# A change to a kernel

A Trainium2 kernel in raw Bass. Each change is traced through the code before it is run; then its result is given, and at the end why.

## The inputs

From the reference program:

~~~python
D_MODEL = 1024
BATCH = 1
SEQ = 256
DEPTH = 2
PLE_DIM = 256
N_MIXERS = 2
D_FF = 2816
FFN_HALF = 0.5
MLA_HEADS = 16
MLA_Q_RANK = 512
MLA_KV_RANK = 256
MLA_NOPE = 64
MLA_ROPE = 32
MLA_V = 64
ROPE_THETA = 10000.0
FOX_HEADS = 16
FOX_HEAD_DIM = 64
Q_BLOCK = 128
EPS = 1e-6
N_MLA_LAYERS = (DEPTH + N_MIXERS - 1) // N_MIXERS
N_FOX_LAYERS = DEPTH // N_MIXERS
DEPTH_2 = 1
BRANCH_W = D_MODEL // 2
POOL_WINDOWS = (2, 4, 8, 16)
N_POOL_GROUPS = len(POOL_WINDOWS)
POOL_GROUP_W = BRANCH_W // N_POOL_GROUPS
DILATED_GROUPS = ((128, 1), (512, 4), (2048, 16))
N_ATT_GROUPS = len(DILATED_GROUPS)
HEAD_DIM = 64
HEADS_PER_GROUP = BRANCH_W // HEAD_DIM
N_ATT_HEADS = N_ATT_GROUPS * HEADS_PER_GROUP
QKV_W = N_ATT_HEADS * HEAD_DIM
NUM_BUCKETS = 32
MAX_DISTANCE = 1024
IN_W = 2 * BRANCH_W + 3 * QKV_W + BRANCH_W + 2 * D_MODEL
RMS_EPS = 1e-6
NEG_INF = -1e30
_drawn_inputs = setup_inputs
def setup_inputs(seed=0):
    out = dict(first_inputs(seed))
    for name, value in second_inputs(seed + 1).items():
        if name != "x":
            out[name + "_2"] = value
    return out
def setup_inputs(seed=0):
    import zlib
    import numpy as np
    out = dict(_drawn_inputs(seed))
    spreads = {}
    factors = {'mla_g_q_lat': 3.292,
     'mla_g_qn': 3.404,
     'mla_g_kn': 3.43,
     'fox_g_qn': 3.068,
     'fox_g_kn': 2.706,
     'norm_gain_2': 3.971,
     'b_gate_2': 28.701,
     'rel_bias_2': 4.641,
     'pool_scale_2': 3.137}
    for name, (base, spread) in spreads.items():
        noise = np.random.default_rng([zlib.crc32(name.encode()), seed]).standard_normal(out[name].shape)
        drawn = base * np.exp(spread * noise) if base else spread * noise
        out[name] = __import__('jax').numpy.asarray(drawn.astype(out[name].dtype))
    for name, factor in factors.items():
        out[name] = (out[name] * factor).astype(out[name].dtype)
    return out
~~~

## The kernel

This version passes the check below. Parts that the changes do not touch are left out, as marked.

~~~python
from contextlib import ExitStack
import numpy as np
import concourse.bass as bass
from concourse import mybir
F32 = mybir.dt.float32
F32R = mybir.dt.float32r
BF16 = mybir.dt.bfloat16
I32 = mybir.dt.int32
ALU = mybir.AluOpType
ACT = mybir.ActivationFunctionType
AX = mybir.AxisListType.X
P = 128
S = 256
NT = S // P
D = 1024
DK = D // P
FF = 2816
FCH = FF // 256
PLE = 256
H = 16
QR, KVR, ROPE, NOPE = 512, 256, 32, 64
DQ = NOPE + ROPE
LAT = QR + KVR + ROPE
HD = 64
# ... lines 25 to 27 left out
RING = 4
GC = 2048
# ... lines 30 to 40 left out
RES, RUN = 4, 64
# ... lines 42 to 49 left out
def plan():
# ... lines 51 to 67 left out
    at = {}
    for name, kind in order:
        at[name] = (g, q, tuple(f), tuple(r))
# ... lines 71 to 75 left out
PLAN, NGROUPS = plan()
def heads_at():
    before = {"mla": (1, 1, 1, 0), "fox": (0, 0, 0, 3), "b2": (0, 0, 0, 2)}
    return {n: tuple([a + b for a, b in zip(PLAN[n][x], before[n])] for x in (2, 3)) for n in before}
HEADS = heads_at()
TABLE_AT = (2, 4, 6)
S_FILL = 10
OT_READS = tuple(HEADS["mla"][1][b] + H for b in range(4))
# ... lines 84 to 102 left out
def build(nc, I, out):
    with ExitStack() as ctx:
        def sem(name):
            return ctx.enter_context(nc.semaphore(name))
# ... lines 107 to 113 left out
        raw = sb("raw", [P, RING, GC])
        wh = sb("wh", [P, RING, GC], F32R)
        wl = sb("wl", [P, RING, GC], F32R)
        h = sb("h", [P, NT, D])
        hn = sb("hn", [P, NT, D])
        x_at = top[0]
        xh = sb("xh", [P, DK, S], F32R)
        xl = sb("xl", [P, DK, S], F32R)
# ... lines 122 to 124 left out
        identb = sb("identb", [P, P], BF16)
        nidentb = sb("nidentb", [P, P], BF16)
        causal = sb("causal", [P, 2 * P], BF16)
# ... lines 128 to 136 left out
        kss = sb("kss", [P, NT])
        hss = sb("hss", [P, 4, H])
# ... lines 139 to 146 left out
        def region():
            at = [0]
            def x(name, shape, dt=F32, offset=None):
                n = int(np.prod(shape[1:])) * (2 if dt == BF16 else 4)
                o = at[0] if offset is None else offset
                at[0] = max(at[0], o + (n + 31) // 32 * 32)
                return nc.alloc_sbuf_tensor_at(name, list(shape), dt, offset=XB + o)
# ... lines 154 to 163 left out
        gate = x("gate", [P, NT, D])
# ... lines 165 to 167 left out
        vn = x("vn", [P, NT, H * HD])
        lat = x("lat", [P, NT, QR + KVR])
        o_l = NT * (H * DQ * 2 + H * HD + QR + KVR) * 4
        lh = x("lh", [P, 6, S], F32R)
        ll = x("ll", [P, 6, S], F32R)
        qkT = x("qkT", [P, 2, 2 * S], offset=o_l)
        probs = x("probs", [P, 2, 3 * P])
        pT = x("pT", [P, 2, 3 * P])
        sqb = x("sqb", [P, 2, H * DQ], offset=o_l + 12 * 1024)
        rt = x("rt", [P, 4, H, 16])
        kpe = x("kpe", [P, NT, ROPE])
        kpr = x("kpr", [P, NT, ROPE])
        x = region()
        x("below", [P, 1], offset=2 * (2 * FCH * S * 4) + 2 * (2 * NT * 256 * 4) - 32)
# ... lines 182 to 243 left out
        acc_t = ctx.enter_context(nc.psum_tensor("acc", [P, NT, 2, 512], F32))
        M = ctx.enter_context(nc.psum_tensor("misc", [P, 4, 512], F32))
# ... lines 246 to 249 left out
        def acc(q, t):
            return acc_t[:, t, q % 2, :]
# ... lines 252 to 256 left out
        oh_done = sem("oh_done")
        p_in = sem("p_in")
        raw_in = [sem(f"raw_in{i}") for i in range(RING)]
        piece_in = [sem(f"piece_in{i}") for i in range(DK)]
# ... lines 261 to 263 left out
        hi_done = sem("hi_done")
        lo_done = sem("lo_done")
        w_used = sem("w_used")
        acc_ready = sem("acc_ready")
        acc_read = [sem(f"acc_read{i}") for i in range(2)]
        m_ready = [sem(f"m_ready{i}") for i in range(4)]
        m_read = [sem(f"m_read{i}") for i in range(4)]
# ... lines 271 to 276 left out
        ah_done = sem("ah_done")
        gate_done = sem("gate_done")
        lat_sq = sem("lat_sq")
# ... lines 280 to 285 stand in the diff
        heads_ready = sem("heads_ready")
        q_rotated = sem("q_rotated")
        max_done = sem("max_done")
# ... lines 289 to 317 left out
        def tile_ready(eng, q, t, g, i=0, di=0):
            if t == 0 or g is None:
                eng.wait_ge(acc_ready, q + 1 + di * i)
            else:
                eng.wait_ge(w_used, g + 1 + 2 * di * i)
# ... lines 323 to 341 left out
        def _(sp):
# ... lines 343 to 363 left out
            def ffn(name, w_in, w_out):
                g0 = PLAN[name][0]
# ... lines 366 to 426 left out
            for t in range(NT):
                sp.wait_ge(y_done, t + 1)
                for n in range(2):
                    sp.dma_start(by_rest[2 * t + n], hn[RUN * n:RUN * n + RUN, t, :]).then_inc(y_out, 16)
            sp.wait_ge(y_out, 16 * 2 * NT)
        def rows_ready(eng, r, t):
            if r == 0:
                eng.wait_ge(x_in[t], 16)
            elif r in (4, 8):
                eng.wait_ge(h_added, NT * (r // 4 - 1) + t + 1)
            else:
                q = {1: PLAN["f0"][1] + 12, 2: PLAN["mla"][1] + 11 + H, 3: PLAN["f1"][1] + 12,
                     5: PLAN["f2"][1] + 12, 6: PLAN["fox"][1] + 8, 7: PLAN["f3"][1] + 12,
                     9: PLAN["b2"][1] + B2_OUT + 1}[r]
                eng.wait_ge(acc_read[q % 2], acc_reads(q) - 1 + t)
        def x_cols(x, r, k, t):
            if r == 8:
                x = zh if x is xh else zl
                return x[:, k, :].rearrange("p (a t j) -> p a t j", a=RES, t=NT)[:, :, t, :]
            return x[:, k, t * P:(t + 1) * P]
        def turned(r, k, t):
            m = M[:, 2 * t + k % 2, (k // 2) * P:(k // 2 + 1) * P]
# ... lines 449 to 454 stand in the diff
        def _(pe):
            warm = hn[:, 1, 0:320].bitcast(BF16)
# ... lines 457 to 459 left out
            def wait_group(g, i=0):
                pe.wait_ge(lo_done, g - 1 + RING * i)
# ... lines 462 to 464 left out
            def open_tile(q, t):
                if q >= 2:
                    pe.wait_ge(acc_read[q % 2], acc_reads(q - 2) - 1 + t)
            def open_m(b, reads):
                if reads:
                    pe.wait_ge(m_read[b], reads)
# ... lines 471 to 474 left out
            def tall_group(g, q, ah_, al_, k0, kts, n, first, last, x_wait=None):
                s = g % RING
                for k in range(kts):
                    if x_wait:
                        for t in range(NT):
                            x_wait(t, k0 + k)
                    for t in range(NT):
                        mm = products(acc(q, t)[:, 0:n], ah_[:, k0 + k, t * P:(t + 1) * P],
                                      al_[:, k0 + k, t * P:(t + 1) * P],
                                      wh[:, s, k * n:(k + 1) * n], wl[:, s, k * n:(k + 1) * n],
                                      first and k == 0, last and k == kts - 1)
                        if last and t == 0 and k == kts - 1:
                            mm.then_inc(acc_ready, 1)
                mm.then_inc(w_used, 1)
            def wide_tile(g, q, t, ah_, al_, k0, first, last, between=None, x_wait=None):
                s = g % RING
                for k in range(2):
                    if x_wait:
                        x_wait(t, k0 + k)
                    if between and k == 1:
                        between()
                    xa = ah_[:, k0 + k, t * P:(t + 1) * P]
                    xb = al_[:, k0 + k, t * P:(t + 1) * P]
                    st, en = first and k == 0, last and k == 1
                    for n in range(2):
                        r = slice(k * D + n * 512, k * D + (n + 1) * 512)
                        pe.matmul(acc(q + n, t), xa, wh[:, s, r], start=st, stop=False)
                        pe.matmul(acc(q + n, t), xa, wl[:, s, r], start=False, stop=False)
                    for n in range(2):
                        r = slice(k * D + n * 512, k * D + (n + 1) * 512)
                        mm = pe.matmul(acc(q + n, t), xb, wh[:, s, r], start=False, stop=en)
                        if en and t == 0:
                            mm.then_inc(acc_ready, 1)
                if t == NT - 1:
                    mm.then_inc(w_used, 1)
            def wide_first(g, q, ah_, al_):
# ... lines 511 to 519 left out
                mm.then_inc(w_used, 1)
            def wide_stage(g0, q, ah_, al_, kts, k_first=0, x_wait=None, between=None, tiled=False):
                if not tiled:
                    open_acc(q)
                    open_acc(q + 1)
                last = kts // 2 - 1
                for t in range(NT):
                    if tiled:
                        open_tile(q, t)
                        open_tile(q + 1, t)
                    for j in range(last + 1):
                        if t == 0:
                            wait_group(g0 + j)
                        wide_tile(g0 + j, q, t, ah_, al_, k_first + 2 * j, j == 0, j == last,
                                  between if t and j == last else None, x_wait)
            def turn(b, cols, src, rows=P, m=ident):
                return pe.transpose(M[0:rows, b, cols], src, m[:, :])
            def turn_rows(name, t, rows=h, opened=None):
                rd = opened or PLAN[name][3]
                for b in (2 * t, 2 * t + 1):
                    open_m(b, rd[b])
                for k in range(DK):
                    o = (k // 2) * P
                    mm = turn(2 * t + k % 2, slice(o, o + P), rows[:, t, k * P:(k + 1) * P])
                    if k >= DK - 2:
                        mm.then_inc(m_ready[2 * t + k % 2], 1)
            def turn_h(name, r):
                def work():
                    rows_ready(pe, r, 0)
                    turn_rows(name, 0)
                return work
            def x_wait(name):
                rd = PLAN[name][3]
                return lambda t, k: pe.wait_ge(m_read[2 * t + k % 2], rd[2 * t + k % 2] + k // 2 + 1)
            def first_fill(name, r, g, q, n=512):
                ready = x_wait(name)
# ... lines 556 to 568 stand in the diff
                                      xl[:, k, t * P:(t + 1) * P], wh[:, s, c:c + n], wl[:, s, c:c + n],
                                      k == 0, k == DK - 1)
                        if t == 0 and k == DK - 1:
                            mm.then_inc(acc_ready, 1)
                        if t == NT - 1 and k % 4 == 3:
                            mm.then_inc(w_used, 1)
            def ffn(name, nname, r, after, r_after, with_p=None):
                g0, q0, f0, r0 = PLAN[name]
# ... lines 577 to 630 left out
            def heads(ready):
                base = HEADS["mla"][1]
                sq = PLAN["mla"][1] + S_FILL
                def step(i):
# ... lines 635 to 643 left out
                    if 0 <= i - 1 < H:
# ... lines 645 to 648 left out
                        qT, kT = qkT[0:DQ, s, 0:S], qkT[0:DQ, s, S:2 * S]
                        open_acc(sq + j)
                        sc = acc(sq + j, 0)
# ... lines 652 to 658 stand in the diff
                        pe.wait_ge(acc_read[(sq + j) % 2], acc_reads(sq + j))
                        open_m(2, base[2] + j)
                        for n in range(3):
                            mm = turn(2, slice(n * P, (n + 1) * P), probs[:, j % 2, n * P:(n + 1) * P])
                        mm.then_inc(m_ready[2], 1)
                    if 0 <= i - 3 < H:
                        j = i - 3
                        pe.wait_ge(m_read[2], base[2] + j + 1)
                        open_m(3, base[3] + j)
                        blocks = [[(0, 0)], [(1, 0), (2, 1)]]
                        for t in range(NT):
                            for n, (col, kt) in enumerate(blocks[t]):
                                mm = pe.matmul(M[:, 3, t * HD:(t + 1) * HD], pT[:, j % 2, col * P:(col + 1) * P],
                                               vn[:, kt, j * HD:(j + 1) * HD],
# ... lines 673 to 682 stand in the diff
            rows_ready(pe, 0, 0)
            turn_rows("n0", 0)
            ffn("f0", "n0", 0, "n1", 1)
            g, q, f, r = PLAN["mla"]
            first_fill("n1", 1, g, q, LAT - QR)
            def turn_latents(ks, fill):
                pe.wait_ge(acc_read[fill % 2], acc_reads(fill))
                for k in ks:
                    if k % 2 == 0:
                        open_m(k // 2, r[k // 2])
                    for t in range(NT):
                        o = (k % 2) * S + t * P
                        mm = turn(k // 2, slice(o, o + P), lat[:, t, k * P:(k + 1) * P])
# ... lines 696 to 706 stand in the diff
                if c == 0:
                    pe.wait_ge(m_read[2], r[2] + 1)
                for n in range(2):
                    fill = q + MLA_KV_FILL[c] + n
                    open_acc(fill)
                    for t in range(NT):
# ... lines 713 to 716 left out
                        mm.then_inc(acc_ready if t == 0 else (kv_ready, w_used)[n], 1)
                    if c + n == 0:
                        turn_latents(range(4), q + 1)
            for c in range(2):
                keys_values(c)
                for n in (2 * c, 2 * c + 1):
                    open_acc(q + MLA_Q_FILL[n])
                    wait_group(g + MLA_Q[n])
                    tall_group(g + MLA_Q[n], q + MLA_Q_FILL[n], lh, ll, 0, 4, 4 * DQ, True, True,
                               None if n else lambda t, k: pe.wait_ge(m_read[k // 2], r[k // 2] + 1))
            def mla_ready(i):
                if i % 8 == 0:
                    pe.wait_ge(q_rotated, i // 8 + 1)
                    pe.wait_ge(heads_ready, NT * (i // 8 + 1))
# ... lines 731 to 740 stand in the diff
                fr = PLAN["f1" if name == "p0" else "f3"][3][2]
                ready = x_wait(nname)
                def gate_wait(t, k):
                    if t == 0 and k == DK - 2:
                        rows_ready(pe, r, 1)
                        turn_rows(nname, 1)
                    ready(t, k)
                wide_stage(g, q, xh, xl, DK, 0, gate_wait, None, True)
# ... lines 749 to 751 left out
                for t in range(NT):
                    for n in range(2):
# ... lines 754 to 760 left out
                        mm.then_inc(acc_ready if t == 0 else (proj_ready, w_used)[n], 1)
# ... lines 762 to 972 left out
            for c in range(len(B2_CHUNKS)):
# ... lines 974 to 1000 left out
                if c == 10:
# ... lines 1002 to 1009 left out
                    mm.then_inc(acc_ready, 1)
                if c == 11:
# ... lines 1012 to 1018 left out
                    mm.then_inc(acc_ready, 1)
# ... lines 1020 to 1038 left out
            wide_stage(g + 36, q + B2_OUT, zh, zl, DK, 0, merged_wait, None, True)
        @block.scalar
        def _(act):
            act.dma_start(ident[:, :], I["c_mats"][0]).then_inc(ident_in, 16)
            act.dma_start(gains[:, :], I["gains"]).then_inc(gains_in, 16)
            done = [2]
            def raw_at(g):
                return 32 * (g // RING + (g % RING >= 2))
            def piece(k):
                w = slice(512 * (k % 4), 512 * (k % 4) + 512)
                act.wait_ge(piece_in[k], 16)
                act.activation(wh[:, k // 4, w], raw[:, k // 4, w], ACT.Copy).then_inc(piece_hi, 1)
            def split(g, i=0):
                s, n = g % RING, columns(g)
                act.wait_ge(raw_in[s], raw_at(g) + 32 * i)
                if g >= RING:
                    act.wait_ge(w_used, g - RING + 1 + RING * i)
                act.activation(wh[:, s, 0:n], raw[:, s, 0:n], ACT.Copy).then_inc(hi_done, 1)
            def split_half(n):
                g = done[0]
                s, w = g % RING, slice(n * GC // 2, (n + 1) * GC // 2)
                act.wait_ge(raw_in[s], raw_at(g))
                act.wait_ge(w_used, g - RING + 1)
                e = act.activation(wh[:, s, w], raw[:, s, w], ACT.Copy)
                if n:
                    e.then_inc(hi_done, 1)
                    done[0] += 1
            def split_to(n):
# ... lines 1067 to 1072 stand in the diff
                   .then_inc(sq_done, 1)
            def round_x(name, r, t, k):
                f, rd = PLAN[name][2:]
# ... lines 1076 to 1081 left out
                act.activation(x_cols(xh, r, k, t), turned(r, k, t), ACT.Copy,
                               scale=gains[:, c:c + 1]).then_inc(xh_done, 1)
            def norm(name, r, before=None, gate=False):
                for t in range(NT):
                    for k in range(DK):
                        if r + t == 0 and k != 1:
                            piece(max(k - 1, 0))
# ... lines 1089 to 1098 stand in the diff
            def ffn(name, r):
                g0, q0, f0, _ = PLAN[name]
                def silus(c, i=0):
                    q, g = q0 + c, g0 + 2 * c + 1
                    for t in range(NT):
# ... lines 1104 to 1106 left out
                        act.activation(sg[:, c % 2, t, :], acc(q, t)[:, 0:256], ACT.Silu,
                                       scale=rstd[:, t:t + 1]).then_inc(silu_done, 1)
                def round_a(c, i=0):
                    b = c % 2
                    act.wait_ge(m_ready[b], f0[b] + c // 2 + 1 + i)
                    act.activation(ah[:, bass.ds(i * 4 + 2 * c, 2), :],
                                   M[:, b, :].rearrange("p (k n) -> p k n", k=2), ACT.Copy).then_inc(ah_done, 1)
# ... lines 1114 to 1142 left out
            act.wait_ge(m_read[3], PLAN["n1"][3][3])
# ... lines 1144 to 1146 left out
            for t in range(NT):
# ... lines 1148 to 1150 left out
                act.activation(kpr[:, t, :], acc(q, t)[:, KVR:KVR + ROPE], ACT.Square, scale=rstd[:, t:t + 1],
                               accum_out=kss[:, t:t + 1]).then_inc(lat_sq, 1)
            def round_latents(ks):
                for k in ks:
                    act.wait_ge(m_ready[k // 2], f[k // 2] + 1)
                    c = G_QLAT + k
                    act.activation(lh[:, k, :], M[:, k // 2, (k % 2) * S:(k % 2 + 1) * S], ACT.Copy,
                                   scale=gains[:, c:c + 1]).then_inc(lh_done, 1)
# ... lines 1159 to 1180 left out
            def square_queries(c, t):
                w = slice(768 * c, 768 * c + 768)
                q = PLAN["mla"][1]
                for n in (2 * c, 2 * c + 1):
                    fill = q + MLA_Q_FILL[n]
                    act.wait_ge(acc_read[fill % 2], acc_reads(fill))
                act.wait_ge(heads_ss, 2 * NT * c + NT)
                act.activation(sqb[:, t, w], qn[:, t, w], ACT.Square).then_inc(heads_sq, 1)
            def queries(n):
# ... lines 1190 to 1192 left out
                act.activation(qn[:, 0, 384 * n:384 * n + 384], acc(fill, 0)[:, 0:384], ACT.Copy,
                               scale=lrs[:, 0, 0:1]).then_inc(acc_read[fill % 2], 1)
# ... lines 1195 to 1212 left out
            def heads():
                f, _ = HEADS["mla"]
                sq = PLAN["mla"][1] + S_FILL
                def step(i):
                    if i < H:
                        tb, tn = i % 2, i // 2
                        act.wait_ge(m_ready[tb], f[tb] + tn + 1)
                        if i >= 2:
                            act.wait_ge(acc_ready, sq + i - 1)
                        act.activation(qkT[0:DQ, i % 2, 0:S], M[0:DQ, tb, 0:S], ACT.Copy,
                                       scale=headg[0:DQ, 0:1]).then_inc(m_read[tb], 1)
                    j = i - 1
                    if 0 <= j < H:
                        act.wait_ge(max_done, j + 1)
                        if j >= 2:
                            act.wait_ge(m_ready[2], f[2] + j - 1)
                        for t, (a, b) in enumerate(((0, P), (P, 3 * P))):
                            act.activation(probs[:, j % 2, a:b], acc(sq + j, 0)[:, a:b], ACT.Exp,
                                           bias=nmx[:, t, j:j + 1], scale=hrs[:, t, j:j + 1],
                                           accum_out=rs[:, t, j:j + 1]).then_inc(acc_read[(sq + j) % 2], 1)
                return step
            def round_rows(fills):
                for b in range(4):
                    act.wait_ge(m_ready[b], fills[b] + 1)
                    t = b // 2
                    act.activation(xh[:, b % 2::2, t * P:(t + 1) * P], M[:, b, :].rearrange("p (k n) -> p k n", k=4),
                                   ACT.Copy).then_inc(oh_done, 1)
# ... lines 1240 to 1249 stand in the diff
            ffn("f1", 2)
            def ple(name, nname, r, after, r_after):
                g, q, _, _ = PLAN[name]
                def sigmoids(t):
                    for n in range(2):
                        tile_ready(act, q + n, t, g + 3)
                        act.activation(gate[:, t, 512 * n:512 * n + 512], acc(q + n, t), ACT.Sigmoid,
                                       scale=scaled(r, t)).then_inc(acc_read[(q + n) % 2], 1)
# ... lines 1258 to 1276 left out
            def even(i):
                if i < PAIRS:
                    act.wait_ge(m_ready[0], hf[0] + 2 * i + 1)
                    act.activation(qTf[:, :], M[:, 0, 0:S], ACT.Copy, scale=headg[:, 2:3]).then_inc(m_read[0], 1)
                if i in FOX_TURN:
                    j = FOX_TURN[i]
                    act.wait_ge(m_ready[3], hf[3] + turned_at(i) + 1)
                    act.activation(oh[:, j, :], M[:, 3, 0:S], ACT.Copy).then_inc(oh_done, 1)
            def odd(i):
                j = i - 1
                if 0 <= j < PAIRS:
                    act.wait_ge(m_ready[3], hf[3] + probs_at(j) + 1)
                    act.activation(pTf[:, 1, :], M[:, 3, 0:3 * P], ACT.Copy).then_inc(m_read[3], 1)
# ... lines 1290 to 1301 left out
            for n, c in enumerate(FOX_CHUNKS):
# ... lines 1303 to 1314 left out
                for t in range(NT):
# ... lines 1316 to 1318 left out
                    if c < 4:
# ... lines 1320 to 1322 left out
                        act.activation(sqf[:, m % 2, t, :], acc(fill, t), ACT.Square,
                                       scale=scaled(5, t)).then_inc(heads_sq, 1)
                    else:
                        act.activation(vf[:, t, 512 * (c - 4):512 * (c - 3)], acc(fill, t), ACT.Copy,
                                       scale=rstd[:, t:t + 1]).then_inc(acc_read[fill % 2], 1)
# ... lines 1328 to 1370 left out
            for c, (what, j) in enumerate(B2_CHUNKS):
# ... lines 1372 to 1404 left out
                if c == 12:
                    pf = q + B2_YAT
                    for k in range(4):
                        act.wait_ge(acc_ready, pf + 1)
                        act.activation(yah[:, k, :], acc(pf, k // 2)[:, (k % 2) * S:(k % 2 + 1) * S], ACT.Copy,
                                       scale=gains[:, G_POOL + k:G_POOL + k + 1]).then_inc(oh_done, 1)
                if c == 14:
                    pf = q + B2_YBT
                    for b in range(2):
                        act.wait_ge(acc_ready, pf + 1)
                        act.activation(ybh[:, 2 * b:2 * b + 2, :], acc(pf, b).rearrange("p (k n) -> p k n", k=2),
                                       ACT.Copy).then_inc(oh_done, 1)
            split_to(g + 39)
            for b in range(4):
# ... lines 1419 to 1422 left out
                act.activation(zh[:, b % 2::2, t * P:(t + 1) * P], M[:, b, :].rearrange("p (k n) -> p k n", k=4),
                               ACT.Copy).then_inc(oh_done, 1)
# ... lines 1425 to 1427 left out
        def _(dve):
            done = [2]
            steps = [0]
            def link(ins):
                steps[0] += 1
                ins.then_inc(v_step, 1)
                dve.wait_ge(v_step, steps[0])
# ... lines 1435 to 1439 left out
            def split(g, i=0):
                s, n = g % RING, columns(g)
                dve.wait_ge(hi_done, g - 1 + RING * i)
                dve.tensor_tensor(wl[:, s, 0:n], raw[:, s, 0:n], wh[:, s, 0:n].bitcast(F32), ALU.subtract)\
                   .then_inc(lo_done, 1)
            def split_quarter(n):
                g = done[0]
                s, w = g % RING, slice(n * GC // 4, (n + 1) * GC // 4)
                dve.wait_ge(hi_done, g - 1)
                e = dve.tensor_tensor(wl[:, s, w], raw[:, s, w], wh[:, s, w].bitcast(F32), ALU.subtract)
                if n == 3:
                    e.then_inc(lo_done, 1)
                    done[0] += 1
            def split_half(n):
                g = done[0]
                s, w = g % RING, slice(n * GC // 2, (n + 1) * GC // 2)
                dve.wait_ge(hi_done, g - 1)
                e = dve.tensor_tensor(wl[:, s, w], raw[:, s, w], wh[:, s, w].bitcast(F32), ALU.subtract)
                if n:
                    e.then_inc(lo_done, 1)
                    done[0] += 1
            def split_to(n):
# ... lines 1462 to 1467 stand in the diff
                dve.scalar_tensor_tensor(x_cols(xl, r, k, t), turned(r, k, t), gains[:, c:c + 1],
                                         x_cols(xh, r, k, t).bitcast(F32),
                                         ALU.mult, ALU.subtract).then_inc(m_read[2 * t + k % 2], 1)
            def rest(name, r, t):
                for k in range(DK):
                    if r + t == 0 and k != 1:
                        piece(max(k - 1, 0))
                    rest_x(name, r, t, k, DK * t + k)
# ... lines 1476 to 1525 left out
            def residual(q, g, scale, t):
                for n in range(2):
                    tile_ready(dve, q + n, t, g)
                    part = h[:, t, 512 * n:512 * n + 512]
# ... lines 1530 to 1535 stand in the diff
                        split_to(done[0] + more)
                    rest(name, r, t)
                if more == 1:
                    split_to(done[0] + more)
            def ffn(name, r, after):
                g0, q0, f0, _ = PLAN[name]
# ... lines 1542 to 1573 left out
                if name in ("f1", "f3"):
                    dve.wait_ge(ph_done, 1 if name == "f1" else 2)
                    dve.tensor_tensor(pl[:, :, :], pair(M[:, 2, :]), ph[:, :, :].bitcast(F32), ALU.subtract)\
                       .then_inc(m_read[2], 1)
                if g0 == 0:
                    for j, c in enumerate(TABLE_AT):
                        split_to(g0 + 2 * FCH + c + 3)
                        dve.wait_ge(m_ready[3], f0[3] + j + 1)
# ... lines 1582 to 1588 stand in the diff
            piece(DK - 1)
            rest("n0", 0, 1)
            ffn("f0", 0, "n1")
            g, q, f, r = PLAN["mla"]
# ... lines 1593 to 1616 left out
            for t in range(NT):
                dve.wait_ge(lat_sq, 2 * NT + t + 1)
                dve.tensor_scalar(lat[:, t, 0:QR], acc(q + 1, t), rstd[:, t:t + 1], None, ALU.mult)\
# ... lines 1620 to 1631 stand in the diff
                                  AX, ALU.add).then_inc(heads_ss, 1)
            def scale_keys(c, t):
                dve.wait_ge(heads_rstd, 2 * NT * c + t + 1)
                kv = heads3(kn[:, t, :], DQ)[:, 8 * c:8 * c + 8]
                by = hrs[:, 2 + t, 8 * c:8 * c + 8].unsqueeze(2)
                dve.tensor_tensor(kv[:, :, 0:NOPE], kv[:, :, 0:NOPE], by.to_broadcast([P, 8, NOPE]), ALU.mult)
                dve.tensor_tensor(kv[:, :, NOPE:DQ], kpe[:, t, :].unsqueeze(1).to_broadcast([P, 8, ROPE]),
                                  by.to_broadcast([P, 8, ROPE]), ALU.mult).then_inc(heads_ready, 1)
            def keys_values(c, n):
# ... lines 1641 to 1643 left out
                else:
                    dve.wait_ge(w_used, g + MLA_KV[c] + 1)
# ... lines 1646 to 1651 left out
                dve.tensor_scalar(qn[:, 1, 384 * n:384 * n + 384], acc(fill, 1)[:, 0:384], lrs[:, 0, 1:2], None,
                                  ALU.mult).then_inc(acc_read[fill % 2], 1)
            keys_values(0, 0)
# ... lines 1655 to 1661 stand in the diff
            for t in range(NT):
                rotate(dve, kpe[:, t, 0:16], kpe[:, t, 16:32], [tab[:, 1, t, c, :] for c in range(4)],
                       [kpr[:, 0, 0:16], kpr[:, 0, 16:32], kpr[:, 1, 0:16], kpr[:, 1, 16:32]], link)
            queries(1)
            for t in range(NT):
                sum_queries(0, t)
            keys_values(1, 0)
            split_to(g + 10)
            keys_values(1, 1)
            for t in range(NT):
# ... lines 1672 to 1678 stand in the diff
                sq = PLAN["mla"][1] + S_FILL
                def step(i):
                    j = i - 1
                    if 0 <= j < H:
                        dve.wait_ge(acc_ready, sq + j + 1)
                        sc = acc(sq + j, 0)
# ... lines 1685 to 1690 left out
                    if i < H:
                        tb, tn = i % 2, i // 2
                        dve.wait_ge(m_ready[tb], f[tb] + tn + 1)
                        if i >= 2:
                            dve.wait_ge(acc_ready, sq + i - 1)
# ... lines 1696 to 1699 left out
                    if 0 <= j < H:
# ... lines 1701 to 1703 left out
                        dve.tensor_copy(pT[:, j % 2, :], M[:, 2, 0:3 * P]).then_inc(m_read[2], 1)
# ... lines 1705 to 1707 left out
                    if 0 <= j < H:
                        dve.wait_ge(m_ready[3], f[3] + j + 1)
                        dve.wait_ge(rin_done, j + 1)
                        dve.tensor_tensor(hn[:, :, j * HD:(j + 1) * HD],
                                          M[:, 3, 0:2 * HD].rearrange("p (t d) -> p t d", t=NT),
# ... lines 1713 to 1720 stand in the diff
                                      M[:, b, :].rearrange("p (k n) -> p k n", k=4),
                                      xh[:, b % 2::2, t * P:(t + 1) * P].bitcast(F32), ALU.subtract)\
                       .then_inc(m_read[b], 1)
            def matrix_out(g, q, r, nname):
                residual(q, g + 3, 1.0, 0)
                split_to(g + 6)
                rest(nname, r, 0)
                residual(q, g + 3, 1.0, 1)
                split_to(done[0] + 1)
                rest(nname, r, 1)
# ... lines 1731 to 1744 stand in the diff
                g, q, _, _ = PLAN[name]
                def embed(t, n):
                    fill = q + 2 + n
                    if t == 0:
                        dve.wait_ge(acc_ready, fill + 1)
                    elif n == 0:
                        dve.wait_ge(proj_ready, 1 if name == "p0" else 2)
                    else:
                        dve.wait_ge(w_used, g + 5)
# ... lines 1754 to 1779 left out
            def sum_heads(m):
                for t in range(NT):
                    dve.wait_ge(heads_sq, 8 + 2 * m + t + 1)
                    dve.tensor_reduce(hss[:, t, 8 * (m % 2):8 * (m % 2) + 8], heads3(sqf[:, m % 2, t, :], HD),
                                      AX, ALU.add).then_inc(heads_ss, 1)
# ... lines 1785 to 1898 left out
            def odd(i):
                if i < NU:
                    grp, n = UNITS[i]
                    for lane in range(2):
# ... lines 1903 to 1905 left out
                        sc, pv = M[:, lane, :], pr2[:, lane, :]
# ... lines 1907 to 1912 left out
                        else:
                            wv = win[:, i % 2, 256 * lane:256 * lane + 256].rearrange("p (m k) -> p m k", m=2)
                            by = "p (m t k) -> p m t k"
                            pv, sc = (v.rearrange(by, m=2, t=NT) for v in (pv, sc))
# ... lines 1917 to 2045 left out
        def _(pool):
            steps = [0]
            def link(ins):
                steps[0] += 1
                ins.then_inc(p_step, 1)
                pool.wait_ge(p_step, steps[0])
# ... lines 2052 to 2190 left out
def constants():
# ... lines 2192 to 2207 left out
    at = np.arange(S) % RES * RUN + np.arange(S) // RES
# ... lines 2209 to 2237 left out
    feed, I = {}, {}
    for name, a in arrays.items():
        feed[f"in_{name}_dram"] = a
        I[name] = nc.dram_tensor(f"in_{name}_dram", a.shape, mybir.dt.from_np(a.dtype), kind="ExternalInput").ap()
# ... lines 2242 to 2245 left out
~~~

## The check

Each version is built for the chip and then run in the instruction-level simulator with its race detector on. The run must end, and the outputs must be finite and agree with the reference within bounds. A version can fail by a data race, a semaphore race, a deadlock, NaN or inf, wrong values, a read of memory that it has not written, or a refusal by the build. The simulator fills memory that was never written with NaN and refuses most reads of bytes that still belong to an earlier tile.

## Change 1, to the kernel above

~~~diff
--- before.py
+++ after.py
@@ -280,6 +280,8 @@
         lat_rstd = sem("lat_rstd")
         lh_done = sem("lh_done")
         kv_ready = sem("kv_ready")
+        hi_half = sem("hi_half")
+        lo_half = sem("lo_half")
         heads_sq = sem("heads_sq")
         heads_ss = sem("heads_ss")
         heads_rstd = sem("heads_rstd")
@@ -449,6 +451,7 @@
             return m.rearrange("p (j a) -> p a j", a=RES) if r == 8 else m
         BY_FEATURES = [(t, k + j) for k in range(0, DK, 2) for t in range(NT) for j in range(2)]
         SMALL = 10
+        TURN_AT = {"n1": 4}
         FIRST_SILU = {"f0": 0, "f1": 1, "f2": 2, "f3": 3}
         OH = {"mla": 0, "fox": 4, "b2": 4 + PAIRS}
         @block.tensor
@@ -556,13 +559,13 @@
                 for t in range(NT):
                     open_tile(q, t)
                     for k in range(DK):
+                        if t == 0 and k == TURN_AT.get(name, DK - 2):
+                            rows_ready(pe, r, 1)
+                            turn_rows(name, 1)
                         if t == 0 and g == 0:
                             pe.wait_ge(piece_lo, k + 1)
                         elif t == 0 and k % 4 == 0:
                             wait_group(g + k // 4)
-                        if t == 0 and k == DK - 2:
-                            rows_ready(pe, r, 1)
-                            turn_rows(name, 1)
                         ready(t, k)
                         s, c = (g + k // 4) % RING, (k % 4) * n
                         mm = products(acc(q, t)[:, 0:n], xh[:, k, t * P:(t + 1) * P],
@@ -652,7 +655,7 @@
                         pe.matmul(sc[:, 0:P], qT[:, 0:P], kT[:, 0:P], start=True, stop=False)
                         pe.matmul(sc[:, 0:P], identb[:, :], causal[:, P:2 * P], start=False, stop=True)
                         pe.matmul(sc[:, P:3 * P], qT[:, P:S], kT, start=True, stop=False)
-                        pe.matmul(sc[:, P:3 * P], identb[:, :], causal[:, :],
+                        pe.matmul(sc[:, 2 * P:3 * P], identb[:, :], causal[:, P:2 * P],
                                   start=False, stop=True).then_inc(acc_ready, 1)
                     if 0 <= i - 2 < H:
                         j = i - 2
@@ -673,10 +676,34 @@
                                                start=n == 0, stop=n == len(blocks[t]) - 1)
                         mm.then_inc(m_ready[3], 1)
                 return step
-            def turn_o():
-                pe.wait_ge(m_read[3], OT_READS[3])
-                for t in range(NT):
-                    turn_rows("mla", t, hn, OT_READS)
+            def turn_o(t, k):
+                b, o = 2 * t + k % 2, (k // 2) * P
+                pe.wait_ge(m_read[3], HEADS["mla"][1][3] + 2 * k + 2)
+                open_m(b, OT_READS[b])
+                mm = turn(b, slice(o, o + P), hn[:, t, k * P:(k + 1) * P])
+                if k >= DK - 2:
+                    mm.then_inc(m_ready[b], 1)
+            def o_slot(k, n):
+                g = PLAN["mla"][0] + 10 + k // 2
+                return g % RING, slice((k % 2) * D + n * 512, (k % 2) * D + (n + 1) * 512)
+            def o_high(k, first):
+                wait_group(PLAN["mla"][0] + 10 + k // 2)
+                pe.wait_ge(oh_done, OH["mla"] + k % 2 + 1)
+                for n in range(2):
+                    s, w = o_slot(k, n)
+                    fill = PLAN["mla"][1] + 10 + H + n
+                    if first:
+                        open_tile(fill, 0)
+                    pe.matmul(acc(fill, 0), xh[:, k, 0:P], wh[:, s, w], start=first, stop=False)
+                    pe.matmul(acc(fill, 0), xh[:, k, 0:P], wl[:, s, w], start=False, stop=False)
+            def o_low(k, last):
+                pe.wait_ge(m_read[k % 2], OT_READS[k % 2] + 1)
+                for n in range(2):
+                    s, w = o_slot(k, n)
+                    mm = pe.matmul(acc(PLAN["mla"][1] + 10 + H + n, 0), xl[:, k, 0:P], wh[:, s, w],
+                                   start=False, stop=last)
+                    if last:
+                        mm.then_inc(acc_ready, 1)
             def o_wait(t, k):
                 pe.wait_ge(m_read[2 * t + k % 2], OT_READS[2 * t + k % 2] + 1)
             pe.wait_ge(ident_in, 16)
@@ -696,11 +723,16 @@
                     if k % 2:
                         mm.then_inc(m_ready[k // 2], 1)
             open_acc(q + 1)
+            def between(t, k):
+                if (t, k) == (0, 2):
+                    wait_group(g + 2)
+                if (t, k) == (0, 6):
+                    turn_latents(range(4, 6), q)
+            pe.wait_ge(lo_half, 1)
             for k in range(2):
-                wait_group(g + 2 + k)
-                tall_group(g + 2 + k, q + 1, xh, xl, 4 * k, 4, QR, k == 0, k == 1)
-                if k == 0:
-                    turn_latents(range(4, 6), q)
+                if k:
+                    wait_group(g + 2 + k)
+                tall_group(g + 2 + k, q + 1, xh, xl, 4 * k, 4, QR, k == 0, k == 1, between)
             def keys_values(c):
                 s = (g + MLA_KV[c]) % RING
                 wait_group(g + MLA_KV[c])
@@ -731,10 +763,27 @@
                     fill = q + MLA_KV_FILL[i // 8] + 1
                     pe.wait_ge(acc_read[fill % 2], acc_reads(fill))
             step = heads(mla_ready)
-            for i in range(H + 3):
+            for i in range(H + 1):
                 step(i)
-            turn_o()
-            wide_stage(g + 10, q + 10 + H, xh, xl, DK, 0, o_wait, turn_h("n2", 2))
+            for k in range(DK - 1):
+                turn_o(0, k)
+            step(H + 1)
+            o_high(0, True)
+            step(H + 2)
+            o_low(0, False)
+            o_high(2, False)
+            o_low(2, False)
+            turn_o(0, DK - 1)
+            for k in range(DK):
+                turn_o(1, k)
+            for k in (4, 6, 1, 3, 5, 7):
+                o_high(k, False)
+                o_low(k, k == DK - 1)
+            open_tile(q + 10 + H, 1)
+            open_tile(q + 11 + H, 1)
+            for j in range(DK // 2):
+                wide_tile(g + 10 + j, q + 10 + H, 1, xh, xl, 2 * j, j == 0, j == DK // 2 - 1,
+                          turn_h("n2", 2) if j == DK // 2 - 1 else None, o_wait)
             ffn("f1", "n2", 2, "n3", 3, with_p=0)
             def ple(name, nname, r, after, r_after):
                 g, q, _, _ = PLAN[name]
@@ -1067,6 +1116,15 @@
                 for g in range(done[0], min(n, NGROUPS)):
                     split(g)
                 done[0] = max(done[0], min(n, NGROUPS))
+            def split_halves():
+                g = done[0]
+                s = g % RING
+                act.wait_ge(raw_in[s], raw_at(g))
+                act.wait_ge(w_used, g - RING + 1)
+                for n in range(2):
+                    w = slice(n * GC // 2, (n + 1) * GC // 2)
+                    act.activation(wh[:, s, w], raw[:, s, w], ACT.Copy).then_inc((hi_half, hi_done)[n], 1)
+                done[0] += 1
             def squares(r, t):
                 rows_ready(act, r, t)
                 act.activation(hn[:, t, :], h[:, t, :], ACT.Square, accum_out=ssq[:, t:t + 1])\
@@ -1089,10 +1147,18 @@
                         round_x(name, r, t, k)
                     if before and t + 1 < NT:
                         before(t + 1)
-                    if not gate:
-                        squares(r, t)
-                        if t + 1 < NT and r:
-                            split_to(done[0] + 1)
+                    if gate:
+                        continue
+                    if r == 1 and t:
+                        split_halves()
+                        squares(r, 0)
+                        split_to(done[0] + 1)
+                        squares(r, 1)
+                        continue
+                    if r != 1 and t == (0 if r else NT - 1):
+                        split_to(done[0] + 1)
+                    for n in (t,) if r > 1 else range(NT) if t and not r else ():
+                        squares(r, n)
             def scaled(r, t):
                 act.wait_ge(rstd_done, NT * r + t + 1)
                 return rstd[:, t:t + 1]
@@ -1240,10 +1306,10 @@
             step = heads()
             for i in range(H + 1):
                 step(i)
-                if i < NT:
-                    square_queries(1, i)
-                if 1 <= i < 7:
-                    split_half((i + 1) % 2)
+                if 2 <= i < 2 + NT:
+                    square_queries(1, i - 2)
+                if 4 <= i < 10:
+                    split_half(i % 2)
             round_rows(OT_FILLS)
             split_to(g + 16)
             norm("n2", 2)
@@ -1462,6 +1528,16 @@
                 for g in range(done[0], min(n, NGROUPS)):
                     split(g)
                 done[0] = max(done[0], min(n, NGROUPS))
+            def split_halves():
+                g = done[0]
+                s = g % RING
+                for n in range(2):
+                    w = slice(n * GC // 2, (n + 1) * GC // 2)
+                    if n:
+                        dve.wait_ge(hi_done, g - 1)
+                    dve.tensor_tensor(wl[:, s, w], raw[:, s, w], wh[:, s, w].bitcast(F32), ALU.subtract)\
+                       .then_inc((lo_half, lo_done)[n], 1)
+                done[0] += 1
             def rest_x(name, r, t, k, n):
                 dve.wait_ge(xh_done, NT * DK * r + n + 1)
                 c = NORM_GAIN[r] + k
@@ -1530,6 +1606,17 @@
                     dve.scalar_tensor_tensor(part, acc(q + n, t), scale, part, ALU.mult, ALU.add)\
                        .then_inc(acc_read[(q + n) % 2], 1)
             def next_norm(name, r, q, g, scale, more=1):
+                if name == "n1":
+                    at = TURN_AT[name]
+                    residual(q, g, scale, 0)
+                    for k in range(DK):
+                        if k == at:
+                            residual(q, g, scale, 1)
+                        rest_x(name, r, 0, k, k)
+                    rest(name, r, 1)
+                    dve.wait_ge(hi_half, 1)
+                    split_halves()
+                    return
                 for t in range(NT):
                     residual(q, g, scale, t)
                     if t and more == 2:
@@ -1582,7 +1669,7 @@
                         w = 256 if j == 2 else 448
                         dve.tensor_copy(tsb[:, 448 * j:448 * j + w], M[0:H8, 3, 0:w]).then_inc(m_read[3], 1)
                 split_to(g0 + 3 * FCH + 2)
-                next_norm(after, r + 1, q0 + FCH, g0 + 3 * FCH - 1, 0.5, {"n1": 0, "n3": 2, "n7": 2}.get(after, 1))
+                next_norm(after, r + 1, q0 + FCH, g0 + 3 * FCH - 1, 0.5, {"n3": 2, "n7": 2}.get(after, 1))
             dve.memset(hn[:, 1, 0:320], 0.0).then_inc(warm_set, 1)
             dve.wait_ge(gains_in, 16)
             rest("n0", 0, 0)
@@ -1620,12 +1707,11 @@
                    .then_inc(acc_read[(q + 1) % 2], 1)
             split_to(g + 7)
             heads3 = lambda ap, d: ap.rearrange("p (h d) -> p h d", d=d)
-            def sum_keys(c):
-                for t in range(NT):
-                    dve.wait_ge(heads_sq, 2 * NT * c + t + 1)
-                    o = hss[:, 2 + t, 8 * c:8 * c + 8]
-                    link(dve.tensor_reduce(o, heads3(sqb[:, t, 1024 * c:1024 * c + 512], NOPE), AX, ALU.add))
-                    dve.tensor_scalar(o, o, kss[:, t:t + 1], None, ALU.add).then_inc(heads_ss, 1)
+            def sum_keys(c, t):
+                dve.wait_ge(heads_sq, 2 * NT * c + t + 1)
+                o = hss[:, 2 + t, 8 * c:8 * c + 8]
+                link(dve.tensor_reduce(o, heads3(sqb[:, t, 1024 * c:1024 * c + 512], NOPE), AX, ALU.add))
+                dve.tensor_scalar(o, o, kss[:, t:t + 1], None, ALU.add).then_inc(heads_ss, 1)
             def sum_queries(c, t):
                 dve.wait_ge(heads_sq, 2 * NT * c + NT + t + 1)
                 dve.tensor_reduce(hss[:, t, 8 * c:8 * c + 8], heads3(sqb[:, t, 768 * c:768 * c + 768], DQ),
@@ -1655,7 +1741,8 @@
             rest_latents(range(4))
             keys_values(0, 1)
             split_to(g + 8)
-            sum_keys(0)
+            for t in range(NT):
+                sum_keys(0, t)
             queries(0)
             split_to(g + 9)
             dve.wait_ge(acc_read[q % 2], acc_reads(q))
@@ -1672,7 +1759,6 @@
                 scale_keys(0, t)
             queries(2)
             split_to(g + 11)
-            sum_keys(1)
             queries(3)
             def heads():
                 f, r = HEADS["mla"]
@@ -1713,8 +1799,8 @@
                                           rin[:, :, j:j + 1].to_broadcast([P, NT, HD]), ALU.mult)\
                            .then_inc(m_read[3], 1)
                 return step
-            def rest_rows(done):
-                for b in range(4):
+            def rest_rows(done, banks):
+                for b in banks:
                     t = b // 2
                     dve.wait_ge(oh_done, done + b + 1)
                     dve.tensor_tensor(xl[:, b % 2::2, t * P:(t + 1) * P],
@@ -1731,14 +1817,18 @@
             first = done[0]
             step = heads()
             for i in range(H + 3):
+                if i == H + 2:
+                    rest_rows(OH["mla"], range(1))
                 step(i)
-                if 5 <= i < 4 * (g + 14 - first + 1) + 1:
-                    split_quarter((i - 1) % 4)
-                if 1 <= i < 1 + NT:
-                    sum_queries(1, i - 1)
-                if 3 <= i < 3 + NT:
-                    scale_keys(1, i - 3)
-            rest_rows(OH["mla"])
+                if i < NT:
+                    sum_keys(1, i)
+                elif i in (3, 6):
+                    sum_queries(1, i // 6)
+                elif 4 <= i < 4 + NT:
+                    scale_keys(1, i - 4)
+                elif 7 <= i < 7 + 4 * (g + 14 - first):
+                    split_quarter((i - 7) % 4)
+            rest_rows(OH["mla"], range(1, 4))
             matrix_out(g + 10, q + 10 + H, 2, "n2")
             ffn("f1", 2, "n3")
             def ple(name, nname, r, after):
~~~

### Trace

1. Hunks in order.
   - New semaphores `hi_half`, `lo_half`; constant `TURN_AT = {"n1": 4}`.
   - `first_fill`: the turn of rows t=1 (banks 2, 3) moves to k=4 for n1.
   - Scores: the mask matmul narrows to `sc[:, 2P:3P]` with `causal[:, P:2P]`.
   - `turn_o` becomes per block; new `o_slot`, `o_high`, `o_low` split tile 0 of the output projection.
   - Latent groups g+2 and g+3 take `between` as `x_wait`, and PE waits `lo_half`.
   - The tail of the heads loop is reordered.
   - ACT: `split_halves`, `norm` reordered, `square_queries(1, t)` moved from trips 0, 1 to trips 2, 3, split halves to trips 4..9.
   - DVE: `split_halves`, an n1 path in `next_norm`, `sum_keys(c, t)` per tile and moved into the heads loop, `rest_rows` by banks, `sum_queries(1, t)` moved to trips 3 and 6, `scale_keys(1, t)` to 4, 5, quarters to 7..18.

2. Half splits. f0 takes 33 groups, so mla g=33; DVE reaches `next_norm` after `split_to(g0 + 3 * FCH + 2)`, done=35=g+2. ACT's half 0 raises `hi_half` after `w_used` >= 32; DVE waits `hi_half` 1, writes columns 0:1024 of `wl` and raises `lo_half`. PE waits `lo_half` 1 and uses k=0, 1, which are 512 columns each. At (0, 2) `wait_group(g + 2)` asks `lo_done` >= 34, raised after half 1. The bytes are covered. Group g+3 is awaited separately, and `turn_latents(range(4, 6), q)` at (0, 6) writes bank 2 only, while accumulation is in the acc bank of q+1. Nothing collides.

3. Does TURN_AT=4 deadlock? PE consumes k=0..3 of tile 0, then needs `residual(…, 1)`. DVE does `rest_x` 0..3, then that residual, whose waits concern f0 fills already complete. ACT rounds blocks k=0..5 of tile 0 without needing tile 1. No cycle.

4. Is the narrow mask safe? `sc[:, P:3P]` starts over both key tiles of query tile 1; columns P:2P are keys 0..127 against queries 128..255, with no causal restriction, and the diagonal block keeps the same triangular half that tile 0 uses. On the chip the missing stop on P:2P is harmless: the Trainium skill's PSUM page states that `last_mm` has no observable effect on hardware.

5. Tail. After `step(16)` PE has issued PV for heads 0..13; `turn_o(0, 6)` waits base+14, which DVE trip 16 supplies. The even blocks fill bank 0, and `m_ready[0]` rises at k=6. `o_high(0)` needs `oh_done` +1, given by ACT's b=0 after its heads loop. `o_low(0)` needs `m_read[0]`, given by `rest_rows(OH["mla"], range(1))` before DVE's step 18. PE has already passed `step(18)` then. DVE quarters run i=7..18: twelve, three groups if `first` is g+11, as `split_to(g + 11)` leaves it. The odd k follow `turn_o(0, 7)`. This is consistent.

6. Moved sums and scratch bytes. In the region, `lh` and `ll` are [P, 6, 256] at 4 bytes, 6144 each. The formula for `o_l` adds two H*DQ tensors, `vn` and `lat`, placing it where `lh` begins. So `ll` ends at o_l+12288. `qkT` is put back at `offset=o_l`, 4096 bytes, which leaves `at[0]` at o_l+12288. Then:
   - `probs`, 2*384*4 = 3072 bytes: o_l+12288 to o_l+15360;
   - `pT`, 3072 bytes: o_l+15360 to o_l+18432;
   - `sqb`, `offset=o_l + 12 * 1024`, 2*1536*4 = 12288 bytes: o_l+12288 to o_l+24576.

   Thus `sqb[:, 0, 0:768]` is `probs` and `sqb[:, 0, 768:1536]` is `pT`, both of its slots. `sqb[:, 1]` lies beyond. The opening lines of the region are left out, but the formula and the 12 KiB offset agree with this placement.

7. Who touches those bytes in c=1? `square_queries(1, 0)` writes `w = slice(768, 1536)` of `sqb[:, 0]`: exactly `pT[:, 0]` and `pT[:, 1]`. `sum_queries(1, 0)` reads the same range; `square_keys(1)` and `sum_keys(1, 0)` touch 1024:1536 of it earlier. Before the change the write came after ACT trip 0 and the sum after DVE trip 1, while the pT copy of head 0 belongs to trip 2 (PE transposes j = i-2). The sum preceded the reuse on DVE.

8. After the change, by hand. DVE trips 0 and 1 end with `sum_keys(1, 0)` and `sum_keys(1, 1)`: `heads_ss` reaches 6. ACT trip 2 waits `max_done` 2, raised by DVE's first block of trip 2, then writes probs of head 1, then runs `square_queries(1, 0)`, whose waits are `acc_read` of the query fills and `heads_ss` 6. DVE trip 2, after its max block, runs `dve.tensor_copy(pT[:, j % 2, :], M[:, 2, 0:3 * P])` for head 0. PE's trip 3 reads `pT[:, 0]` for PV. DVE trip 3 copies head 1 into `pT[:, 1]`, and only afterwards does `sum_queries(1, 0)` run.

9. Is ACT's write ordered with head 0's copy by any wait? ACT's last DVE waits are `max_done` 2 and `heads_ss` 6, both before the copy. The copy depends on `m_ready[2]` for head 0, hence probs 0, from ACT trip 1; that does not follow the squares. DVE's wait for `heads_sq` 7 comes only after trip 3. So two engines write the same SBUF bytes with nothing between them, and PE reads one of them for PV. The overview page of the skill calls engines independent unless a semaphore separates them.

   The exact trip index of the copy stands on left-out lines; still, PV of head 0 at PE trip 3 waits `m_read[2]`, and the DVE's own PV work of head 0 needs it, so the copy precedes the sum of trip 3.

10. Consequences also include wrong query norms or a spoiled head 0, but the race detector sees the unordered accesses first. The other moves, `scale_keys` at 4, 5 and `sum_queries(1, 1)` at 6, come before head 8 and use `sqb[:, 1]`, free of the overlap. Whether the pool's order admits the delay stands on left-out lines.

11. Forecast: the decisive fault is the square of queries tile 0 in ACT trip 2, aliased with `pT` of heads 0 and 1. It is unordered on every schedule, so a data race is expected to be reported first; wrong values would follow it.

Verdict before the run: it fails with a data race (chance of passing: 8 in 100).

### Result

The version failed with a data race.

~~~text
RaceCondition: Single-core race (core 0)
WRITE(sqb_97) without proper synchronization with prior op WRITE(pT_96) which is DVE instruction #227, but this WRITE is only synchronized with DVE instructions through #225.
Prior Instruction I-8680 : DVE TensorCopy wait:S[m_ready2]>=4 out=[dt.float32@pT_96_set:[[768, 128], [1, 384]]] in=[dt.float32@misc_set+1024:[[2048, 128], [1, 384]]]  update:S[m_read2]++1
Current Instruction I-6943 : ACT Activation wait:S[heads_ss]>=6 out=[dt.float32@sqb_97_set+768:[[3072, 128], [1, 768]]] in=[dt.float32@qn_88_set+768:[[3072, 128], [1, 768]], 0, 1, 0] func=ActivationFunctionType.Square  update:S[heads_sq]++1
~~~

## Trying a fix

Steps 6 to 9 found it. WRITE(sqb_97) at +768, waiting `heads_ss` >= 6, is `square_queries(1, 0)`; prior WRITE(pT_96), DVE #227, is head 0's copy, beyond #225. Square and sum must both precede that copy: both fit after trip 1, since `sum_keys(1, 1)` ends there.

~~~diff
--- before.py
+++ after.py
@@ -1307,6 +1307,6 @@
             for i in range(H + 1):
                 step(i)
-                if 2 <= i < 2 + NT:
-                    square_queries(1, i - 2)
+                if 1 <= i < 1 + NT:
+                    square_queries(1, i - 1)
                 if 4 <= i < 10:
                     split_half(i % 2)
@@ -1823,6 +1823,6 @@
                 if i < NT:
                     sum_keys(1, i)
-                elif i in (3, 6):
-                    sum_queries(1, i // 6)
+                if 1 <= i < 1 + NT:
+                    sum_queries(1, i - 1)
                 elif 4 <= i < 4 + NT:
                     scale_keys(1, i - 4)
~~~

After its trip 1 DVE sums the keys, raising `heads_ss` to 6, then waits `heads_sq` 7 before the trip 2 copy. ACT's square needs only that count and `max_done` 1, so there is no cycle. Tile 1 follows at trip 2, and the counting order is kept. Key scaling and quarters stay delayed. The remaining risk is a later fault in the reordered output projection, or a pool dependence on left-out lines; earlier sums should only help the latter. Chance of passing: 80 in 100.

The patched version passed the check.

The run confirms that the race is gone and no other fault shows; it was not run on a chip. The patch cures the fault. It puts the query sums back after trips 1 and 2, as in the passing kernel, and leaves the query squares one trip later than there instead of two. Tile 1's move back, not tested alone, was not needed: `sqb[:, 1]` lies beyond `pT`. "must both precede" is false: separate bytes for `pT` would do. "needs only" leaves out the square's `acc_read` waits. "head 0's copy" rests on left-out lines.

## Why change 1 failed

When buffers share bytes, a write to the shared bytes through one must be ordered against the other engines' accesses to those bytes through the other, by a wait or a chain of waits and program order, whatever the buffers' names: the offsets in `region()` put `pT` inside tile 0 of `sqb`. In the passing kernel DVE's wait for ACT's square, made for the query sum, came before the first copy and so ordered the square before that copy.

A chip could give wrong values (not run): by the skill's overview page, engines are ordered by semaphores alone, and the squares or the transposed probabilities could be overwritten before they are read.

The trace in hindsight. The forecast was right. Steps 6 to 9 decided it: the byte sums and the missing wait between square and copy. One clause is false: step 10 has `scale_keys` use `sqb[:, 1]`, but its printed lines touch only `kn`, `kpe` and `hrs`; the verdict does not rest on it. Step 6 rested on the left-out opening of the region, and steps 8 and 9 on left-out lines for the copy's trip. The result settles the overlap and that the copy is not covered by `heads_ss` >= 6. The patched version does not settle step 10's doubt whether the pool's order admits the delayed sums, because it takes them early again.

To carry over. When a change moves an access to scratch in a pipelined loop, add up the byte offsets of the buffers sharing that region. Then check that waits, directly or through another engine's program order, order the moved access against each neighbour's conflicting uses, those before it and those after it.
